# Expert loop of the MoE stage: separate token and row index tiles on GpSimd, and token gathers issued one group of experts ahead

A Trainium2 kernel in raw Bass, reviewed for correctness before it was run.

## The reference

~~~python
import jax, jax.numpy as jnp
from jax import lax
import numpy as np
D_MODEL = 1024
BATCH = 1
SEQ = 512
DEPTH = 1
CHUNK = 64
RMS_EPS = 1e-6
SSD_HEADS = 16
SSD_HEAD_DIM = 64
SSD_INNER = SSD_HEADS * SSD_HEAD_DIM
SSD_GROUPS = 2
SSD_STATE = 128
CONV_K = 4
CONV_DIM = SSD_INNER + 2 * SSD_GROUPS * SSD_STATE
ATTN_HEADS = 16
ATTN_KV_HEADS = 4
ATTN_HEAD_DIM = 64
ATTN_WIDTH = ATTN_HEADS * ATTN_HEAD_DIM
KV_WIDTH = ATTN_KV_HEADS * ATTN_HEAD_DIM
WINDOW = 128
WINDOW_CHUNKS = WINDOW // CHUNK
BAND = WINDOW_CHUNKS * CHUNK
N_BRANCH = 2
IN_SPLITS = (SSD_INNER, CONV_DIM, SSD_HEADS, ATTN_WIDTH, KV_WIDTH, KV_WIDTH, N_BRANCH * D_MODEL)
IN_WIDTH = SSD_INNER + CONV_DIM + SSD_HEADS + ATTN_WIDTH + 2 * KV_WIDTH + N_BRANCH * D_MODEL
N_EXPERTS = 64
TOP_K = 6
N_ROUTE_GROUPS = 8
TOPK_GROUPS = 4
EXPERT_FF = 256
SHARED_FF = 256
ROUTE_SCALE = 2.5
kernel_name = "hybrid_ssd_swa_moe_adaln_block"
def rms_norm(x, g):
    xf = x.astype(jnp.float32)
    y = xf * lax.rsqrt(jnp.mean(xf * xf, axis=-1, keepdims=True) + RMS_EPS)
    return (y * g.astype(jnp.float32)).astype(x.dtype)
def gated_rms_norm(y, z, g):
    u = (y * jax.nn.silu(z)).astype(jnp.float32)
    u = u.reshape(u.shape[:-1] + (SSD_GROUPS, SSD_INNER // SSD_GROUPS))
    u = u * lax.rsqrt(jnp.mean(u * u, axis=-1, keepdims=True) + RMS_EPS)
    return (u.reshape(y.shape) * g.astype(jnp.float32)).astype(y.dtype)
def causal_depthwise_conv(x, w, b):
    y = lax.conv_general_dilated(
        x, w[:, None, :].astype(x.dtype), window_strides=(1,),
        padding=[(CONV_K - 1, 0)], dimension_numbers=("NWC", "WIO", "NWC"),
        feature_group_count=x.shape[-1])
    return y + b
def ssd_chunked(xh, dt, a, bm, cm):
    bsz, t, h, p = xh.shape
    nc = t // CHUNK
    r = h // SSD_GROUPS
    x_dt = (xh.astype(jnp.float32) * dt[..., None]).reshape(bsz, nc, CHUNK, SSD_GROUPS, r, p)
    bc = bm.astype(jnp.float32).reshape(bsz, nc, CHUNK, SSD_GROUPS, SSD_STATE)
    cc = cm.astype(jnp.float32).reshape(bsz, nc, CHUNK, SSD_GROUPS, SSD_STATE)
    da = (dt * a).reshape(bsz, nc, CHUNK, SSD_GROUPS, r)
    da = jnp.transpose(da, (0, 3, 4, 1, 2))
    a_cs = jnp.cumsum(da, axis=-1)
    causal = jnp.tril(jnp.ones((CHUNK, CHUNK), dtype=bool))
    seg = a_cs[..., :, None] - a_cs[..., None, :]
    lmat = jnp.exp(jnp.where(causal, seg, -jnp.inf))
    cb = jnp.einsum("bclgn,bcsgn->bgcls", cc, bc)
    y_diag = jnp.einsum("bgrcls,bcsgrp->bclgrp", cb[:, :, None] * lmat, x_dt)
    decay_states = jnp.exp(a_cs[..., -1:] - a_cs)
    states = jnp.einsum("bclgn,bgrcl,bclgrp->bcgrpn", bc, decay_states, x_dt)
    chunk_decay = jnp.exp(a_cs[..., -1])
    def step(carry, inp):
        st, dec = inp
        return carry * dec[..., None, None] + st, carry
    init = jnp.zeros((bsz, SSD_GROUPS, r, p, SSD_STATE), jnp.float32)
    _, prev = lax.scan(step, init, (jnp.moveaxis(states, 1, 0), jnp.moveaxis(chunk_decay, -1, 0)))
    prev = jnp.moveaxis(prev, 0, 1)
    y_off = jnp.einsum("bclgn,bcgrpn,bgrcl->bclgrp", cc, prev, jnp.exp(a_cs))
    return (y_diag + y_off).reshape(bsz, t, h, p).astype(xh.dtype)
def alibi_slopes():
    return jnp.asarray(2.0 ** (-8.0 * np.arange(1, ATTN_HEADS + 1) / ATTN_HEADS), dtype=jnp.float32)
def banded_sink_attention(q, k, v, sinks):
    bsz, t, _, d = q.shape
    nc = t // CHUNK
    rep = ATTN_HEADS // ATTN_KV_HEADS
    qc = q.reshape(bsz, nc, CHUNK, ATTN_KV_HEADS, rep, d)
    pad = ((0, 0), (WINDOW_CHUNKS - 1, 0), (0, 0), (0, 0), (0, 0))
    kp = jnp.pad(k.reshape(bsz, nc, CHUNK, ATTN_KV_HEADS, d), pad)
    vp = jnp.pad(v.reshape(bsz, nc, CHUNK, ATTN_KV_HEADS, d), pad)
    kb = jnp.concatenate([kp[:, j:j + nc] for j in range(WINDOW_CHUNKS)], axis=2)
    vb = jnp.concatenate([vp[:, j:j + nc] for j in range(WINDOW_CHUNKS)], axis=2)
    scores = jnp.einsum("bclkrd,bcskd->bckrls", qc, kb).astype(jnp.float32) * (d ** -0.5)
    lpos = jnp.arange(CHUNK)[:, None] + (WINDOW_CHUNKS - 1) * CHUNK
    spos = jnp.arange(BAND)[None, :]
    dist = jnp.abs(lpos - spos).astype(jnp.float32)
    slopes = alibi_slopes().reshape(ATTN_KV_HEADS, rep)
    scores = scores - slopes[:, :, None, None] * dist
    key_chunk = jnp.arange(nc)[:, None] - (WINDOW_CHUNKS - 1) + (jnp.arange(BAND) // CHUNK)[None, :]
    valid = key_chunk >= 0
    scores = jnp.where(valid[None, :, None, None, None, :], scores, -jnp.inf)
    sink = sinks.astype(jnp.float32).reshape(ATTN_KV_HEADS, rep)[None, None, :, :, None, None]
    m = jnp.maximum(jnp.max(scores, axis=-1, keepdims=True), sink)
    pexp = jnp.exp(scores - m)
    probs = pexp / (jnp.sum(pexp, axis=-1, keepdims=True) + jnp.exp(sink - m))
    out = jnp.einsum("bckrls,bcskd->bclkrd", probs.astype(v.dtype), vb)
    return out.reshape(bsz, t, ATTN_WIDTH)
def moe_ffn(n, router_w, router_bias, e_gate, e_up, e_down, s_gate, s_up, s_down):
    tok = n.shape[0]
    scores = jax.nn.sigmoid((n @ router_w).astype(jnp.float32))
    biased = scores + router_bias.astype(jnp.float32)
    grouped = biased.reshape(tok, N_ROUTE_GROUPS, N_EXPERTS // N_ROUTE_GROUPS)
    group_score = jnp.sum(lax.top_k(grouped, 2)[0], axis=-1)
    _, gidx = lax.top_k(group_score, TOPK_GROUPS)
    gmask = jnp.sum(jax.nn.one_hot(gidx, N_ROUTE_GROUPS, dtype=jnp.float32), axis=-2) > 0
    emask = jnp.repeat(gmask, N_EXPERTS // N_ROUTE_GROUPS, axis=-1)
    _, eidx = lax.top_k(jnp.where(emask, biased, -jnp.inf), TOP_K)
    w = jnp.take_along_axis(scores, eidx, axis=-1)
    w = w / jnp.sum(w, axis=-1, keepdims=True) * ROUTE_SCALE
    combine = jnp.sum(jax.nn.one_hot(eidx, N_EXPERTS, dtype=jnp.float32) * w[..., None], axis=1)
    combine = combine.astype(n.dtype)
    out = (jax.nn.silu(n @ s_gate) * (n @ s_up)) @ s_down
    for e in range(N_EXPERTS):
        hid = jax.nn.silu(n @ e_gate[e]) * (n @ e_up[e])
        out = out + (hid @ e_down[e]) * combine[:, e:e + 1]
    return out
def setup_inputs(seed: int = 0) -> dict:
    key = jax.random.key(seed)
    ks = jax.random.split(key, 32)
    L, D = DEPTH, D_MODEL
    f32 = jnp.float32
    nrm = lambda k, shape, s: jax.random.normal(k, shape, f32) * s
    dt0 = jnp.exp(jax.random.uniform(ks[8], (L, SSD_HEADS), f32, np.log(1e-3), np.log(1e-1)))
    return {
        "x": nrm(ks[0], (BATCH, SEQ, D), 1.0),
        "c": nrm(ks[1], (BATCH, D), 1.0),
        "ada_w": nrm(ks[2], (L, D, 6 * D), 0.5 * D ** -0.5),
        "ada_b": nrm(ks[3], (L, 6 * D), 0.02),
        "norm1_g": 1.0 + nrm(ks[4], (L, D), 0.02),
        "w_in": nrm(ks[5], (L, D, IN_WIDTH), D ** -0.5),
        "conv_w": nrm(ks[6], (L, CONV_K, CONV_DIM), CONV_K ** -0.5),
        "conv_b": nrm(ks[7], (L, CONV_DIM), 0.02),
        "dt_bias": dt0 + jnp.log(-jnp.expm1(-dt0)),
        "a_log": jnp.log(jax.random.uniform(ks[9], (L, SSD_HEADS), f32, 1.0, 16.0)),
        "d_skip": 1.0 + nrm(ks[10], (L, SSD_HEADS), 0.1),
        "ssd_norm_g": 1.0 + nrm(ks[11], (L, SSD_INNER), 0.02),
        "attn_sinks": nrm(ks[12], (L, ATTN_HEADS), 0.5),
        "w_branch_ssd": nrm(ks[13], (L, SSD_INNER, D), SSD_INNER ** -0.5),
        "w_branch_attn": nrm(ks[14], (L, ATTN_WIDTH, D), ATTN_WIDTH ** -0.5),
        "w_out": nrm(ks[15], (L, D, D), D ** -0.5),
        "norm2_g": 1.0 + nrm(ks[16], (L, D), 0.02),
        "router_w": nrm(ks[17], (L, D, N_EXPERTS), D ** -0.5),
        "router_bias": nrm(ks[18], (L, N_EXPERTS), 0.01),
        "exp_w_gate": nrm(ks[19], (L, N_EXPERTS, D, EXPERT_FF), D ** -0.5),
        "exp_w_up": nrm(ks[20], (L, N_EXPERTS, D, EXPERT_FF), D ** -0.5),
        "exp_w_down": nrm(ks[21], (L, N_EXPERTS, EXPERT_FF, D), EXPERT_FF ** -0.5),
        "sh_w_gate": nrm(ks[22], (L, D, SHARED_FF), D ** -0.5),
        "sh_w_up": nrm(ks[23], (L, D, SHARED_FF), D ** -0.5),
        "sh_w_down": nrm(ks[24], (L, SHARED_FF, D), SHARED_FF ** -0.5),
        "final_g": 1.0 + nrm(ks[25], (D,), 0.02),
    }
def reference(x, c, ada_w, ada_b, norm1_g, w_in, conv_w, conv_b, dt_bias, a_log, d_skip,
              ssd_norm_g, attn_sinks, w_branch_ssd, w_branch_attn, w_out, norm2_g, router_w,
              router_bias, exp_w_gate, exp_w_up, exp_w_down, sh_w_gate, sh_w_up, sh_w_down, final_g):
    bsz, t, d = x.shape
    split_idx = [int(v) for v in np.cumsum(IN_SPLITS)[:-1]]
    h = x
    for i in range(DEPTH):
        mod = jax.nn.silu(c) @ ada_w[i] + ada_b[i]
        sh1, sc1, g1, sh2, sc2, g2 = [m[:, None, :] for m in jnp.split(mod, 6, axis=-1)]
        n1 = rms_norm(h, norm1_g[i]) * (1.0 + sc1) + sh1
        proj = n1 @ w_in[i]
        z, xbc, dt_raw, q, k, v, gate_logits = jnp.split(proj, split_idx, axis=-1)
        xbc = jax.nn.silu(causal_depthwise_conv(xbc, conv_w[i], conv_b[i]))
        xs, bm, cm = jnp.split(xbc, [SSD_INNER, SSD_INNER + SSD_GROUPS * SSD_STATE], axis=-1)
        dt = jax.nn.softplus((dt_raw + dt_bias[i]).astype(jnp.float32))
        a = -jnp.exp(a_log[i].astype(jnp.float32))
        xh = xs.reshape(bsz, t, SSD_HEADS, SSD_HEAD_DIM)
        y = ssd_chunked(xh, dt, a,
                        bm.reshape(bsz, t, SSD_GROUPS, SSD_STATE),
                        cm.reshape(bsz, t, SSD_GROUPS, SSD_STATE))
        y = (y + d_skip[i][None, None, :, None] * xh).reshape(bsz, t, SSD_INNER)
        ssd_branch = gated_rms_norm(y, z, ssd_norm_g[i]) @ w_branch_ssd[i]
        att = banded_sink_attention(q.reshape(bsz, t, ATTN_HEADS, ATTN_HEAD_DIM),
                                    k.reshape(bsz, t, ATTN_KV_HEADS, ATTN_HEAD_DIM),
                                    v.reshape(bsz, t, ATTN_KV_HEADS, ATTN_HEAD_DIM),
                                    attn_sinks[i])
        attn_branch = att @ w_branch_attn[i]
        gates = jax.nn.sigmoid(gate_logits).reshape(bsz, t, N_BRANCH, d)
        merged = gates[:, :, 0] * ssd_branch + gates[:, :, 1] * attn_branch
        h = h + g1 * (merged @ w_out[i])
        n2 = rms_norm(h, norm2_g[i]) * (1.0 + sc2) + sh2
        ff = moe_ffn(n2.reshape(bsz * t, d), router_w[i], router_bias[i], exp_w_gate[i],
                     exp_w_up[i], exp_w_down[i], sh_w_gate[i], sh_w_up[i], sh_w_down[i])
        h = h + g2 * ff.reshape(bsz, t, d)
    return rms_norm(h, final_g)
_drawn_inputs = setup_inputs
def setup_inputs(seed=0):
    import zlib
    import numpy as np
    out = dict(_drawn_inputs(seed))
    spreads = {}
    factors = {'norm1_g': 3.068,
     'conv_b': 3.757,
     'ssd_norm_g': 10.93,
     'attn_sinks': 36.648,
     'final_g': 22.302,
     'd_skip': 34.236,
     'norm2_g': 3.753}
    for name, (base, spread) in spreads.items():
        noise = np.random.default_rng([zlib.crc32(name.encode()), seed]).standard_normal(out[name].shape)
        drawn = base * np.exp(spread * noise) if base else spread * noise
        out[name] = __import__('jax').numpy.asarray(drawn.astype(out[name].dtype))
    for name, factor in factors.items():
        out[name] = (out[name] * factor).astype(out[name].dtype)
    return out
~~~

## The kernel before

This version passed the check below.

Parts that the change does not touch are left out, as marked.

~~~python
from contextlib import ExitStack
import concourse.bass as bass
from concourse import mybir
ALU = mybir.AluOpType
ACT = mybir.ActivationFunctionType
AX = mybir.AxisListType
F32 = mybir.dt.float32
U32 = mybir.dt.uint32
I32 = mybir.dt.int32
P = 128
SEQ = 512
D = 1024
T = SEQ // P
KC = D // P
EPS = 1e-6
HEADS = 16
HD = 64
GROUPS = 2
HG = HEADS // GROUPS
STATE = 128
XBC = D + 2 * GROUPS * STATE
NXBC = XBC // P
TAPS = 4
KV = 4
CHUNK = 64
NCH = SEQ // CHUNK
PAIRS = HEADS // 2
BANK = 512
OFF_Z = 0
OFF_XBC = D
OFF_DT = OFF_XBC + XBC
OFF_Q = OFF_DT + HEADS
OFF_K = OFF_Q + D
OFF_V = OFF_K + KV * HD
OFF_G = OFF_V + KV * HD
NE = 64
TOPK = 6
RGROUPS = 8
TOPG = 4
FF = 256
ROUTE_SCALE = 2.5
WB = 256
RING = 4
def mixer(nc, a, keep):
# ... lines 45 to 59 left out
    BLK_Z = XBC // WB
    BLK_Q = BLK_Z + D // WB
    BLK_K = BLK_Q + D // WB
    BLK_V = BLK_K + 1
    BLK_M = BLK_V + 1
    BLK_OUT = BLK_M + 4 * (D // WB)
    JOB_DT = 0
    JOB_XBC = 1
    JOB_Z = JOB_XBC + NXBC
    JOB_Q = JOB_Z + T * (D // WB)
    JOB_K = JOB_Q + PAIRS
    JOB_V = JOB_K + 2
    JOBS = JOB_V + T
    fills = iter(range(JOB_Q, JOBS))
    FILL = [[next(fills) for _ in range(2 if g in (0, 9) else 1)] for g in range(3 * T)]
    NVEC = 15
    NLATE = 4 * KC
    with ExitStack() as ctx:
        def sb(name, shape):
            return ctx.enter_context(nc.sbuf_tensor(name, shape, F32))
        def sem(name):
            return ctx.enter_context(nc.semaphore(name))
# ... lines 82 to 113 left out
        ps = ctx.enter_context(nc.psum_tensor("ps", [P, 8, BANK], F32))
        def flat(ap):
            return ap.rearrange("p a b -> p (a b)")
        xn = u = h
# ... lines 118 to 137 left out
        ex = small[:, 96:144]
        def heads(ap):
            return ap.rearrange("p (h d) -> p h d", d=HD)
        def over(ap, n):
            return ap.unsqueeze(2).broadcast_to([ap.shape[0], ap.shape[1], n])
        uss = sb("uss", [P, GROUPS])
# ... lines 144 to 276 left out
        def _(act):
# ... lines 278 to 307 left out
            for k in range(0, KC, 2):
                act.wait_ge(xT_ready, k + 1)
                act.activation(n1T[:, k, :], ps[:, 2 + k % 4, :], ACT.Identity, bias=B1[:, k:k + 1],
                               scale=A1[:, k:k + 1]).then_inc(n1_act, 1)
# ... lines 312 to 403 left out
        def _(dve):
# ... lines 405 to 412 left out
            for t in range(T):
                dve.tensor_scalar(xn[:, t, :], xn[:, t, :], rs[:, t:t + 1], None, ALU.mult).then_inc(normed, 1)
            dve.wait_ge(silc_done, 1)
            for k in range(KC):
# ... lines 417 to 433 left out
            for k in range(1, KC, 2):
                dve.wait_ge(xT_ready, k + 1)
                dve.tensor_scalar(n1T[:, k, :], ps[:, 2 + k % 4, :], A1[:, k:k + 1], B1[:, k:k + 1],
                                  ALU.mult, ALU.add).then_inc(n1_dve, 1)
            dve.wait_ge(a_exp, 1)
            chain(dve.tensor_scalar(dtb[:, 3:4], dtb[:, 2:3], -1.0, None, ALU.mult))
            dve.wait_ge(proj_ready, JOB_DT + 1)
            dve.tensor_scalar(dtw[0], ps[0:HEADS, JOB_DT, :], dtb[:, 0:1], None, ALU.add).then_inc(dt_biased, 1)
            dve.wait_ge(dt_exp, 1)
            e, s, s2, p, relu = dtw[2], dtw[1], dtw[3], dtw[4], dtw[5]
# ... lines 444 to 452 left out
            chain(dve.scalar_tensor_tensor(out=dtw[0], in0=p, scalar=2.0, in1=relu, op0=ALU.mult, op1=ALU.add))
            dve.tensor_scalar(dtw[1], dtw[0], dtb[:, 3:4], None, ALU.mult).then_inc(dtT_done, 1)
            dve.wait_ge(const_step, 4)
            for j in range(NXBC):
# ... lines 457 to 471 left out
            for t in range(T):
# ... lines 473 to 518 left out
                for g in range(GROUPS):
                    ins = dve.tensor_scalar(u[:, t, BANK * g:BANK * g + BANK], u[:, t, BANK * g:BANK * g + BANK],
                                            urs[:, g:g + 1], None, ALU.mult)
                ins.then_inc(u_done, 1)
                dve.wait_ge(uT_ready, t + 1)
# ... lines 524 to 526 left out
            def scores(c):
                s0 = CHUNK if c == 0 else 0
                dve.wait_ge(s_ready, c + 1)
                if c >= 2:
                    dve.wait_ge(pT_ready, c - 1)
                S = prob[:, c % 2, :, s0:]
# ... lines 533 to 538 left out
                dve.tensor_tensor(dsink[:, c % 2, :], sinkc[:, :], mx[:, c % 2, :], ALU.subtract)
                dve.tensor_scalar(nmx[:, c % 2, :], mx[:, c % 2, :], -1.0, None, ALU.mult).then_inc(nmx_done, 1)
            def weights(c):
                s0 = CHUNK if c == 0 else 0
                dve.wait_ge(exp_done, c + 1)
                chain(dve.tensor_tensor(den[:, c % 2, :], rsum[:, c % 2, :], esink[:, c % 2, :], ALU.add))
# ... lines 545 to 554 left out
            for i in range(D // WB):
# ... lines 556 to 565 left out
                if i == 1:
# ... lines 567 to 571 left out
                    chain(dve.tensor_tensor(mod2[:, 0, :], ps[:, 4, 8:16], ab[3], ALU.add))
                    chain(dve.tensor_scalar(mod2[:, 0, :], mod2[:, 0, :], 1.0, None, ALU.add))
                    dve.tensor_tensor(mod2[:, 0, :], mod2[:, 0, :], n2g, ALU.mult).then_inc(late_read, 1)
            dve.wait_ge(late_read, 1)
# ... lines 576 to 585 left out
        def _(pe):
# ... lines 587 to 589 left out
            def turn_x(k):
                for t in range(T):
                    pe.wait_ge(normed, t + 1)
                    if k >= 4 and t == 0:
                        pe.wait_ge(n1_dve if k % 2 else n1_act, k // 2 - 1)
                    ins = pe.transpose(ps[:, 2 + k % 4, P * t:P * t + P],
                                       xn[:, t, :].rearrange("p (f k) -> p k f", k=KC)[:, k, :], ident[:, :])
                ins.then_inc(xT_ready, 1)
            for k in range(4):
                turn_x(k)
# ... lines 600 to 608 left out
            def block_in(n):
                pe.wait_ge(w_slot[n % RING], 16 * (n // RING + 1))
                return ring[:, n % RING, :, :]
            def bank_for(n):
                if n >= 2:
                    pe.wait_ge(*bank_read(n - 2))
                return ps[:, n % 2, :]
            def bank_read(n):
                if n < JOB_XBC:
                    return dt_biased, 1
                if n < JOB_Z:
                    return raw_done, n - JOB_XBC + 1
                return proj_read[n % 2], (n - JOB_Z - (n - JOB_Z) % 2) // 2 + 1
            def features(n, w, lo):
                bank = bank_for(n)
                for k in range(KC):
                    ins = pe.matmul(bank, w[:, k, lo:lo + P], n1T[:, k, :], start=(k == 0), stop=(k == KC - 1))
                ins.then_inc(proj_ready, 1)
                return ins
            def tokens(n, w, t):
                bank = bank_for(n)
# ... lines 630 to 652 left out
            def fill(n):
                if n < JOB_K:
                    m = n - JOB_Q
                    features(n, block_in(BLK_Q + m // 2), P * (m % 2))
                elif n < JOB_V:
                    features(n, block_in(BLK_K), P * (n - JOB_K))
                else:
                    tokens(n, block_in(BLK_V), n - JOB_V)
            def turn_tile(t):
                rows = slice(P * t, P * t + P)
                if t == 0:
                    pe.wait_ge(xbc_done, NXBC)
                    pe.wait_ge(dtok_done, 1)
                else:
                    pe.wait_ge(uT_done, t)
                    pe.wait_ge(y_read, t)
# ... lines 669 to 729 left out
            def qk(c):
                if c == 0:
                    pe.wait_ge(*bank_read(JOBS - 2))
                    pe.wait_ge(*bank_read(JOBS - 1))
                    pe.wait_ge(uT_done, T)
                elif c == 1:
                    pe.wait_ge(y_read, T)
                else:
                    pe.wait_ge(s_read, c - 1)
                s0 = CHUNK if c == 0 else 0
                for j in range(PAIRS):
                    for half in range(2):
# ... lines 742 to 747 left out
            def turn_weights(c):
                s0 = CHUNK if c == 0 else 0
                pe.wait_ge(prob_done, c + 1)
                if c >= 1:
                    pe.wait_ge(pT_done, c)
                else:
                    pe.wait_ge(y_read, T)
                for j in range(PAIRS):
# ... lines 756 to 758 left out
            def values(c):
                nk = CHUNK if c == 0 else P
                v = v_even[0:nk, 0 if c == 0 else (c - 1) // 2, :] if c == 0 or c % 2 else v_odd[:, c // 2 - 1, :]
                pe.wait_ge(pT_done, c + 1)
                if c >= 2:
# ... lines 764 to 778 left out
            for i in range(D // WB):
                for b in range(4):
                    w = block_in(BLK_M + 4 * i + b)
                    src = (n1T, uT, n1T, attT)[b]
                    for jj in range(2):
                        if i >= 1:
                            pe.wait_ge(g_read if b % 2 else g_sig, 4 * (i - 1) + 2 * (b // 2) + jj + 1)
                        for k in range(KC):
                            ins = pe.matmul(ps[:, 4 * jj + b, :], w[:, k, P * jj:P * jj + P], src[:, k, :],
# ... lines 788 to 805 left out
            pe.wait_ge(g_read, 16)
            pe.wait_ge(merged_done, KC)
            for n in range(T * (D // WB)):
                b, t = n // T, n % T
                w = block_in(BLK_OUT + b)
                if n >= 8:
                    pe.wait_ge(o_read, n - 7)
                for k in range(KC):
                    ins = pe.matmul(ps[:, n % 8, 0:WB], mergedT[:, k, P * t:P * t + P], w[:, k, :],
                                    start=(k == 0), stop=(k == KC - 1))
                ins.then_inc(o_ready, 1)
def moe(nc, a, keep):
    h, g2_row, mod2 = keep["h"], keep["g2_row"], keep["mod2"]
    ident, ones, tri, mhalf = keep["ident"], keep["ones"], keep["tri"], keep["mhalf"]
    A2, B2 = mod2[:, 0, :], mod2[:, 1, :]
    U = 4
    GROUPS_OF_E = NE // U
    NROW = SEQ * TOPK
    NONE = 65536.0
    w_gate = a["exp_w_gate"][0].rearrange("e (p k) f -> e p k f", k=KC)
    w_up = a["exp_w_up"][0].rearrange("e (p k) f -> e p k f", k=KC)
    w_down = a["exp_w_down"][0].rearrange("e (p j) d -> e p j d", j=2)
    norm_d = nc.dram_tensor("norm_rows", [SEQ, D], F32, kind="Internal").ap()
    list_d = nc.dram_tensor("token_lists", [SEQ * NE, 4], F32, kind="Internal").ap()
    rows_d = nc.dram_tensor("expert_rows", [NROW, D], F32, kind="Internal").ap()
    out_v = a["out"][0].rearrange("(t p) d -> p t d", p=P)
    with ExitStack() as ctx:
        def sb(name, shape, dt=F32):
            return ctx.enter_context(nc.sbuf_tensor(name, shape, dt))
        def sem(name):
            return ctx.enter_context(nc.semaphore(name))
        gu_w = sb("gu_w", [P, U, 2, KC, FF])
        dn_w = sb("dn_w", [P, U, 2, D])
        hn = sb("hn", [P, T, D])
        n2T = sb("n2T", [P, KC, SEQ])
        xs = sb("xs", [P, U, D])
        xsT = sb("xsT", [P, 2, KC, P])
        gated = sb("gated", [P, 2, FF])
        hid = sb("hid", [P, FF])
        hidT = sb("hidT", [P, 2, P])
        ys = sb("ys", [P, U, D])
        lists = sb("lists", [P, 4 * NE, 4])
        idx = sb("idx", [P, U, 2], U32)
        wgt = sb("wgt", [P, U])
        r_w = sb("r_w", [P, KC, NE])
        r_b = sb("r_b", [P, NE])
        fin_g = sb("fin_g", [P, D])
        ys_flat = ys[:, :, :].rearrange("p u d -> p (u d)")
        n = T * TOPK * NE
        oh = ys_flat[:, 0:n].rearrange("p (t k e) -> p t k e", t=T, k=TOPK)
        tmp = ys_flat[:, n:2 * n].rearrange("p (t k e) -> p t k e", t=T, k=TOPK)
        n *= 2
        score, biased, sel = (ys_flat[:, n + T * NE * i:n + T * NE * (i + 1)].rearrange("p (t e) -> p t e", t=T)
                              for i in range(3))
        top2 = ys_flat[:, n + 3 * T * NE:n + 4 * T * NE].rearrange("p (r w) -> p r w", w=8)
        blank = xsT[:, 0, :, :].rearrange("p k c -> p (k c)")
        logT = xsT[0:NE, 1, 0:4, :].rearrange("p k c -> p (k c)")
        cmp = xsT[:, 1, 4:6, :].rearrange("p k (t g h) -> p (k t) g h", t=2, g=RGROUPS)
        eq = xsT[:, 1, 6:8, :].rearrange("p k (t g h) -> p (k t) g h", t=2, g=RGROUPS)
        low = sb("low", [P, RGROUPS, RGROUPS])
        strict = sb("strict", [P, P])
        iota_e = sb("iota_e", [P, NE])
        gs = sb("gs", [P, T, RGROUPS])
        top8 = sb("top8", [P, T, 8])
        ind = sb("ind", [P, T, 8], U32)
        indf = sb("indf", [P, T, 8])
        s6 = sb("s6", [P, T, TOPK])
        p6 = sb("p6", [P, T, TOPK])
        slot = sb("slot", [P, T, TOPK], U32)
        pay = sb("pay", [P, T, TOPK, 4])
        sums = sb("sums", [P, 32])
        more_groups = sb("more_groups", [P, 1], I32)
        ps = ctx.enter_context(nc.psum_tensor("ps2", [P, 8, BANK], F32))
        shy = hn
        def flat(ap):
            return ap.rearrange("p a b -> p (a b)")
        const_step, const = sem("c2_step"), sem("c2")
        small_in, shared_in, fin_in = sem("small_in"), sem("shared_in"), sem("fin_in")
        squares2, mean2, root2, hn_done, hn_out = sem("squares2"), sem("mean2"), sem("root2"), sem("hn_done"), sem("hn_out")
        hT_ready, n2_act, n2_dve = sem("hT_ready"), sem("n2_act"), sem("n2_dve")
        log_ready, logT_done, logt_ready, score_done = sem("log_ready"), sem("logT_done"), sem("logt_ready"), sem("score_done")
        step = sem("dve_step2")
        sel_done, pos_ready, pos_read = sem("sel_done"), sem("pos_ready"), sem("pos_read")
        blank_out, pay_done, listed, lists_in, count_done = sem("blank_out"), sem("pay_done"), sem("listed"), sem("lists_in"), sem("count_done")
        sgu_ready, sgate_done, shid_done, sht_ready, shT_done, sy_ready, sy_done = (
            sem("sgu_ready"), sem("sgate_done"), sem("shid_done"), sem("sht_ready"), sem("shT_done"), sem("sy_ready"), sem("sy_done"))
        w_in = [sem(f"ew_in{u}") for u in range(U)]
        idx_done = sem("idx_done")
        gathered = [sem(f"gathered{u}") for u in range(U)]
        scattered = [sem(f"scattered{u}") for u in range(U)]
        xT_ready, xT_act, xT_dve = sem("exT_ready"), sem("exT_act"), sem("exT_dve")
        gu_ready, gate_done, hid_done = sem("gu_ready"), sem("gate_done"), sem("hid_done")
        ht_ready, hT_done, y_ready, y_act, y_dve = sem("ht_ready"), sem("hidT_done"), sem("ey_ready"), sem("ey_act"), sem("ey_dve")
        rows_in = [sem(f"rows_in{t}") for t in range(T)]
        fsq_in, fsq_done, fmean, froot, fin_done, stored = sem("fsq_in"), sem("fsq_done"), sem("fmean"), sem("froot"), sem("fin_done"), sem("stored")
        block = ctx.enter_context(nc.Block())
        def expert_loop(eng, count, body):
            body(0, True, False)
            with eng.Fori(1, count - 1) as j:
                body(j, False, False)
            body(count - 1, False, True)
        def load_count(eng):
            eng.wait_ge(count_done, 1)
            return eng.value_load(more_groups[0:1, 0:1], min_val=0, max_val=3 * GROUPS_OF_E) + GROUPS_OF_E
        @block.sync
        def _(sp):
            sp.dma_start(r_w[:, :, :], a["router_w"][0].rearrange("(p k) e -> p k e", k=KC)).then_inc(small_in, 16)
            sp.dma_start(r_b[:, :], a["router_bias"][0:1, :].broadcast_to([P, NE])).then_inc(small_in, 16)
            sp.dma_start(gu_w[:, U - 1, 0, :, :], a["sh_w_gate"][0].rearrange("(p k) f -> p k f", k=KC)).then_inc(shared_in, 16)
            sp.dma_start(gu_w[:, U - 1, 1, :, :], a["sh_w_up"][0].rearrange("(p k) f -> p k f", k=KC)).then_inc(shared_in, 16)
            sp.dma_start(dn_w[:, U - 1, :, :], a["sh_w_down"][0].rearrange("(p j) d -> p j d", j=2)).then_inc(shared_in, 16)
            def load(e, u):
                for dst, src in ((gu_w[:, u, 0, :, :], w_gate), (gu_w[:, u, 1, :, :], w_up), (dn_w[:, u, :, :], w_down)):
                    row = src[e] if isinstance(e, int) else src[bass.ds(e, 1)].rearrange("o p k f -> (o p) k f")
                    sp.dma_start(dst, row).then_inc(w_in[u], 16)
            for u in range(U - 1):
                load(u, u)
            sp.wait_ge(hn_done, T)
            sp.dma_start(norm_d.rearrange("(t p) d -> p t d", p=P), hn[:, :, :]).then_inc(hn_out, 16)
            sp.dma_start(fin_g[:, :], a["final_g"].rearrange("(o d) -> o d", o=1).broadcast_to([P, D])).then_inc(fin_in, 16)
            sp.wait_ge(sy_ready, T)
            load(U - 1, U - 1)
            count = load_count(sp)
            def loads(j, first, last):
                experts = [(j & (GROUPS_OF_E - 1)) * U + u for u in range(U)]
                sp.to_reg(experts[0])
                for u in range(U):
                    sp.wait_ge(y_ready, (j - 1) * U + u + 1)
                    load(experts[u], u)
            with sp.Fori(1, count) as j:
                loads(j, False, False)
            all_blocks, all_rows = count * U, count * 16
            sp.to_reg(all_blocks), sp.to_reg(all_rows)
            for u in range(U):
                sp.wait_ge(scattered[u], all_rows)
            sp.wait_ge(y_ready, all_blocks)
            for t in range(T):
                dst = gu_w[:, t, :, :, :].rearrange("p a k f -> p (a k f)")
                for half in range(2):
                    v = rows_d.rearrange("(t p k) d -> p t (k d)", p=P, k=TOPK)[:, t, :]
                    if half == 0:
                        sp.dma_start(dst, v[:, 0:4 * D]).then_inc(rows_in[t], 16)
                    else:
                        sp.dma_start(flat(dn_w[:, t, :, :]), v[:, 4 * D:]).then_inc(rows_in[t], 16)
            for t in range(T):
                sp.wait_ge(fin_done, t + 1)
                sp.dma_start(out_v[:, t, :], h[:, t, :]).then_inc(stored, 16)
            sp.wait_ge(stored, 16 * T)
        @block.gpsimd
        def _(pool):
            pool.memset(low[:, :, :], 1.0).then_inc(const_step, 1)
            pool.memset(blank[:, :], 0.0).then_inc(const_step, 1)
            pool.memset(pay[:, :, :, :], 0.0).then_inc(const_step, 1)
            pool.memset(xs[:, :, :], 0.0).then_inc(const_step, 1)
            pool.iota(iota_e[:, :], [[1, NE]], base=0, channel_multiplier=0,
                      allow_small_or_imprecise_dtypes=True).then_inc(const, 1)
            pool.wait_ge(const_step, 4)
            pool.affine_select(out=low[:, :, :], in_=low[:, :, :], compare_op=ALU.is_gt, fill=0.0,
                               base=0, pattern=[[1, RGROUPS], [-1, RGROUPS]], channel_multiplier=0).then_inc(const, 1)
            pool.tensor_tensor(strict[:, :], tri[:, :], ident[:, :], ALU.subtract).then_inc(const, 1)
            for w in (0, 2):
                pool.iota(blank[:, :].rearrange("p (r w) -> p r w", w=4)[:, :, w], [[0, SEQ * NE // P]], base=int(NONE),
                          channel_multiplier=0, allow_small_or_imprecise_dtypes=True).then_inc(const, 1)
            pool.iota(pay[:, :, :, 0], [[P, T], [0, TOPK]], base=0, channel_multiplier=1,
                      allow_small_or_imprecise_dtypes=True).then_inc(const, 1)
            pool.iota(pay[:, :, :, 2], [[P * TOPK, T], [1, TOPK]], base=0, channel_multiplier=TOPK,
                      allow_small_or_imprecise_dtypes=True).then_inc(const, 1)
            pool.wait_ge(mean2, 1)
            pool.tensor_tensor(sums[:, 0:T], sums[:, 0:T], mhalf[:, 0:T], ALU.pow).then_inc(root2, 1)
            pool.wait_ge(blank_out, 16)
            pool.wait_ge(pay_done, 1)
            for t in range(T):
                for k in range(TOPK):
                    pool.indirect_dma_start(
                        out=list_d[:, :], out_offset=bass.IndirectOffsetOnAxis(ap=slot[:, t, k:k + 1], axis=0),
                        in_=pay[:, t, k, :], in_offset=None, bounds_check=SEQ * NE - 1, oob_is_err=False)\
                        .then_inc(listed, 16)
            pool.wait_ge(listed, 16 * T * TOPK)
            pool.dma_start(lists[:, :, :].rearrange("p (r e) w -> p r (e w)", r=4),
                           list_d.rearrange("(r p e) w -> p r (e w)", r=4, p=P)).then_inc(lists_in, 16)
            pool.wait_ge(lists_in, 16)
            count = load_count(pool)
            last_token, last_row = pool.to_reg(SEQ - 1), pool.to_reg(NROW - 1)
            def scatter(j, u):
                halves = j * U + u + 1
                pool.to_reg(halves)
                pool.wait_ge(lists_in, 16)
                pool.wait_ge(y_act, halves)
                pool.wait_ge(y_dve, halves)
                pool.indirect_dma_start(
                    out=rows_d[:, :], out_offset=bass.IndirectOffsetOnAxis(ap=idx[:, u, 1:2], axis=0),
                    in_=ys[:, u, :], in_offset=None, bounds_check=last_row, oob_is_err=False).then_inc(scattered[u], 16)
            def group(j, first, last):
                for u in range(U):
                    if not first:
                        pool.wait_ge(scattered[u], j * 16)
                        pool.wait_ge(hid_done, (j - 1) * U + u + 1)
                        pool.wait_ge(xT_ready, (j - 1) * U + u + 1)
                    entry = lists[:, bass.ds(j * U + u, 1), :].rearrange("p o w -> p (o w)") if not first else lists[:, u, :]
                    pool.tensor_copy(idx[:, u, :], entry[:, 0:3:2]).then_inc(idx_done, 1)
                    pool.tensor_copy(wgt[:, u:u + 1], entry[:, 1:2]).then_inc(idx_done, 1)
                    copied = (j * U + u + 1) * 2
                    pool.to_reg(copied)
                    pool.wait_ge(hn_out, 16)
                    pool.wait_ge(idx_done, copied)
                    pool.indirect_dma_start(
                        out=xs[:, u, :], out_offset=None, in_=norm_d[:, :],
                        in_offset=bass.IndirectOffsetOnAxis(ap=idx[:, u, 0:1], axis=0),
                        bounds_check=last_token, oob_is_err=False).then_inc(gathered[u], 16)
                    if u >= 2:
                        scatter(j, u - 2)
                    elif not first:
                        scatter(j - 1, u + 2)
            expert_loop(pool, count, group)
            for u in (2, 3):
                scatter(count - 1, u)
            for t in range(T):
                pool.wait_ge(fmean, t + 1)
                pool.tensor_tensor(sums[:, 8 + t:9 + t], sums[:, 8 + t:9 + t], mhalf[:, 0:1], ALU.pow).then_inc(froot, 1)
        @block.scalar
        def _(act):
            for t in range(T):
                act.activation(n2T[:, 2 * t:2 * t + 2, :].rearrange("p k c -> p (k c)"), h[:, t, :], ACT.Square, accum_out=sums[:, t:t + 1]).then_inc(squares2, 1)
            act.wait_ge(const, 5)
            act.dma_start(list_d.rearrange("(p r) w -> p (r w)", p=P), blank[:, :]).then_inc(blank_out, 16)
            for k in range(0, KC, 2):
                act.wait_ge(hT_ready, k + 1)
                act.activation(n2T[:, k, :], ps[:, k % 4, :], ACT.Identity, bias=B2[:, k:k + 1],
                               scale=A2[:, k:k + 1]).then_inc(n2_act, 1)
            act.wait_ge(logt_ready, 1)
            act.activation(score[:, :, :].rearrange("p t e -> p (t e)"), ps[:, 5, 0:T * NE], ACT.Sigmoid).then_inc(score_done, 1)
            def shared_gate(t):
                act.wait_ge(sgu_ready, t + 1)
                if t >= 2:
                    act.wait_ge(shid_done, t - 1)
                act.activation(gated[:, t % 2, :], ps[:, 6 + t % 2, 0:FF], ACT.Silu).then_inc(sgate_done, 1)
            def shared_hT(t):
                act.wait_ge(sht_ready, t + 1)
                act.activation(flat(hidT[:, :, :]), ps[:, 4, 0:2 * P], ACT.Copy).then_inc(shT_done, 1)
            def shared_y(t):
                if t == 0:
                    act.wait_ge(hn_out, 16)
                act.wait_ge(sy_ready, t + 1)
                act.activation(shy[:, t, :], flat(ps[:, 2 * (t % 2):2 * (t % 2) + 2, :]), ACT.Copy).then_inc(sy_done, 1)
            shared_gate(0)
            shared_gate(1)
            for t in range(T):
                shared_hT(t)
                if t + 2 < T:
                    shared_gate(t + 2)
                shared_y(t)
            count = load_count(act)
            def turn_in(i, u):
                act.wait_ge(xT_ready, i + 1)
                for k in range(4):
                    ins = act.activation(xsT[:, u % 2, k, :], ps[:, 0, P * k:P * k + P], ACT.Identity,
                                         bias=B2[:, k:k + 1], scale=A2[:, k:k + 1])
                ins.then_inc(xT_act, 1)
            def half_y(j, u, first):
                if not first:
                    act.wait_ge(scattered[u], j * 16)
                act.wait_ge(y_ready, j * U + u + 1)
                act.activation(ys[:, u, 0:BANK], ps[:, 5, :], ACT.Copy).then_inc(y_act, 1)
            def group(j, first, last):
                for u in range(U):
                    i = j * U + u
                    act.wait_ge(gu_ready, i + 1)
                    act.activation(gated[:, u % 2, :], ps[:, 2 + u % 2, 0:FF], ACT.Silu).then_inc(gate_done, 1)
                    if not (last and u == U - 1):
                        turn_in(i + 1, u + 1)
                    if u >= 1:
                        half_y(j, u - 1, first)
                    elif not first:
                        half_y(j - 1, U - 1, False)
                    act.wait_ge(ht_ready, i + 1)
                    act.activation(flat(hidT[:, :, :]), ps[:, 4, 0:2 * P], ACT.Copy).then_inc(hT_done, 1)
            turn_in(0, 0)
            expert_loop(act, count, group)
            half_y(count - 1, U - 1, False)
            for t in range(T):
                act.wait_ge(fsq_in, t + 1)
                act.activation(ys[:, t, :], h[:, t, :], ACT.Square, accum_out=sums[:, 8 + t:9 + t]).then_inc(fsq_done, 1)
        @block.vector
        def _(dve):
# ... lines 1090 to 1097 left out
            for t in range(T):
                dve.tensor_scalar(hn[:, t, :], h[:, t, :], sums[:, t:t + 1], None, ALU.mult).then_inc(hn_done, 1)
            for k in range(1, KC, 2):
                dve.wait_ge(hT_ready, k + 1)
# ... lines 1102 to 1121 left out
            chain(dve.tensor_reduce(gs[:, :, :], cmp[:, :, :, :], AX.X, ALU.add))
            chain(dve.tensor_scalar(gs[:, :, :], gs[:, :, :], float(TOPG), None, ALU.is_lt))
            chain(dve.tensor_scalar(gs[:, :, :], gs[:, :, :], 1e30, -1e30, ALU.mult, ALU.add))
            b4 = biased[:, :, :].rearrange("p t (g e) -> p t g e", g=RGROUPS)
# ... lines 1126 to 1171 left out
            for t in range(T):
                shared_hid(t)
            count = load_count(dve)
            def turn_in(i, u):
                dve.wait_ge(xT_ready, i + 1)
                for k in range(4, KC):
                    ins = dve.tensor_scalar(xsT[:, u % 2, k, :], ps[:, 1, P * (k - 4):P * (k - 4) + P],
                                            A2[:, k:k + 1], B2[:, k:k + 1], ALU.mult, ALU.add)
                ins.then_inc(xT_dve, 1)
            def half_y(j, u, first):
                if not first:
                    dve.wait_ge(scattered[u], j * 16)
                dve.wait_ge(y_ready, j * U + u + 1)
                dve.tensor_copy(ys[:, u, BANK:], ps[:, 6, :]).then_inc(y_dve, 1)
            def group(j, first, last):
                for u in range(U):
                    i = j * U + u
                    dve.wait_ge(gate_done, i + 1)
                    dve.scalar_tensor_tensor(out=hid[:, :], in0=ps[:, 2 + u % 2, FF:2 * FF], scalar=wgt[:, u:u + 1],
                                             in1=gated[:, u % 2, :], op0=ALU.mult, op1=ALU.mult).then_inc(hid_done, 1)
                    if not (last and u == U - 1):
                        turn_in(i + 1, u + 1)
                    if u >= 1:
                        half_y(j, u - 1, first)
                    elif not first:
                        half_y(j - 1, U - 1, False)
            turn_in(0, 0)
            expert_loop(dve, count, group)
            half_y(count - 1, U - 1, False)
            dve.wait_ge(fin_in, 16)
            for t in range(T):
# ... lines 1203 to 1206 left out
                for k in range(TOPK):
                    row = first4[:, D * k:D * k + D] if k < 4 else last2[:, D * (k - 4):D * (k - 4) + D]
                    chain(dve.tensor_tensor(shy[:, t, :], shy[:, t, :], row, ALU.add))
                chain(dve.tensor_tensor(shy[:, t, :], shy[:, t, :], g2_row[:, :], ALU.mult))
                dve.tensor_tensor(h[:, t, :], h[:, t, :], shy[:, t, :], ALU.add).then_inc(fsq_in, 1)
# ... lines 1212 to 1217 left out
        def _(pe):
            for k in range(KC):
                if k >= 4:
                    pe.wait_ge(n2_dve if k % 2 else n2_act, k // 2 - 1)
                for t in range(T):
                    pe.wait_ge(hn_done, t + 1)
# ... lines 1224 to 1262 left out
            for t in range(T):
                for tt in range(t + 1):
                    pe.matmul(ps[:, 5, T * NE + NE * t:T * NE + NE * t + NE], strict[:, :] if tt == t else ones[:, :],
                              sel[:, tt, :], start=(tt == 0), stop=(tt == t))
            for t in range(T):
                ins = pe.matmul(ps[:, 5, 0:NE], ones[:, :], sel[:, t, :], start=(t == 0), stop=(t == T - 1))
            ins.then_inc(pos_ready, 1)
            for t in range(T):
                shared_down(t)
                if t + 2 < T:
                    shared_gu(t + 2)
            count = load_count(pe)
            def turn_in(j, u):
                pe.wait_ge(gathered[u], (j + 1) * 16)
                for k in range(KC):
                    ins = pe.transpose(ps[:, k // 4, P * (k % 4):P * (k % 4) + P],
                                       xs[:, u, :].rearrange("p (f k) -> p k f", k=KC)[:, k, :], ident[:, :])
                ins.then_inc(xT_ready, 1)
            def down(j, u, first):
                i = j * U + u
                pe.wait_ge(hT_done, i + 1)
                if not (first and u == 0):
                    pe.wait_ge(y_act, i)
                    pe.wait_ge(y_dve, i)
# ... lines 1287 to 1290 left out
                ins.then_inc(y_ready, 1)
            def group(j, first, last):
                for u in range(U):
                    i = j * U + u
                    pe.wait_ge(w_in[u], (j + 1) * 48)
                    pe.wait_ge(xT_act, i + 1)
                    pe.wait_ge(xT_dve, i + 1)
                    if not (first and u < 2):
                        pe.wait_ge(hid_done, i - 1)
                    for k in range(KC):
                        ins = pe.matmul(ps[:, 2 + u % 2, :], xsT[:, u % 2, k, :], gu_w[:, u, :, k, :],
                                        start=(k == 0), stop=(k == KC - 1))
                    ins.then_inc(gu_ready, 1)
                    if u < U - 1:
                        turn_in(j, u + 1)
                    elif not last:
                        turn_in(j + 1, 0)
                    if u >= 1:
                        down(j, u - 1, first)
                    elif not first:
                        down(j - 1, U - 1, False)
                    pe.wait_ge(hid_done, i + 1)
                    for jj in range(2):
                        ins = pe.transpose(ps[:, 4, P * jj:P * jj + P], hid[:, :].rearrange("p (f j) -> p j f", j=2)[:, jj, :],
# ... lines 1315 to 1317 left out
            turn_in(0, 0)
            expert_loop(pe, count, group)
            down(count - 1, U - 1, False)
KEEP = {
    "h": [P, T, D],
# ... lines 1323 to 1329 left out
def hybrid_ssd_swa_moe_adaln_block(nc, a):
    with ExitStack() as ctx:
        keep = {name: ctx.enter_context(nc.sbuf_tensor(f"keep_{name}", shape, F32)) for name, shape in KEEP.items()}
        mixer(nc, a, keep)
        moe(nc, a, keep)
INPUTS = ["x", "c", "ada_w", "ada_b", "norm1_g", "w_in", "conv_w", "conv_b", "dt_bias", "a_log", "d_skip",
          "ssd_norm_g", "attn_sinks", "w_branch_ssd", "w_branch_attn", "w_out", "norm2_g", "router_w",
          "router_bias", "exp_w_gate", "exp_w_up", "exp_w_down", "sh_w_gate", "sh_w_up", "sh_w_down", "final_g"]
def kernel(**inputs):
    import numpy as np
    import concourse.bacc as bacc
    from concourse.bass_utils import run_bass_kernel_spmd
    nc = bacc.Bacc("TRN2", target_bir_lowering=False, num_devices=1)
    arrays, a = {}, {}
    for name in INPUTS:
        array = np.ascontiguousarray(inputs[name])
        arrays[f"in_{name}_dram"] = array
        a[name] = nc.dram_tensor(f"in_{name}_dram", array.shape, mybir.dt.from_np(array.dtype), kind="ExternalInput").ap()
    a["out"] = nc.dram_tensor("out_0_dram", (1, SEQ, D), F32, kind="ExternalOutput").ap()
# ... lines 1349 to 1352 left out
~~~

## The change

The GpSimd program of the expert loop should fetch the token rows of group j+1 while group j is still being computed, so that TensorE does not wait for a gather at the head of each group. The shared `idx` tile, which held both the gather index and the scatter index, becomes two tiles, `token` and `row`, so that the next gather index can be written while the current scatter still needs its own. `gather(j, u)` waits only for the readers of `xs`, `token` and `wgt`. `scatter(j, u, first)` copies its row index itself, and the first group's gathers are issued before the loop.

~~~diff
--- before.py
+++ after.py
@@ -844,9 +844,10 @@
         hid = sb("hid", [P, FF])
         hidT = sb("hidT", [P, 2, P])
         ys = sb("ys", [P, U, D])
         lists = sb("lists", [P, 4 * NE, 4])
-        idx = sb("idx", [P, U, 2], U32)
+        token = sb("token", [P, U], U32)
+        row = sb("row", [P, U], U32)
         wgt = sb("wgt", [P, U])
         r_w = sb("r_w", [P, KC, NE])
         r_b = sb("r_b", [P, NE])
         fin_g = sb("fin_g", [P, D])
@@ -889,9 +890,9 @@
         blank_out, pay_done, listed, lists_in, count_done = sem("blank_out"), sem("pay_done"), sem("listed"), sem("lists_in"), sem("count_done")
         sgu_ready, sgate_done, shid_done, sht_ready, shT_done, sy_ready, sy_done = (
             sem("sgu_ready"), sem("sgate_done"), sem("shid_done"), sem("sht_ready"), sem("shT_done"), sem("sy_ready"), sem("sy_done"))
         w_in = [sem(f"ew_in{u}") for u in range(U)]
-        idx_done = sem("idx_done")
+        token_done, row_done = sem("token_done"), sem("row_done")
         gathered = [sem(f"gathered{u}") for u in range(U)]
         scattered = [sem(f"scattered{u}") for u in range(U)]
         xT_ready, xT_act, xT_dve = sem("exT_ready"), sem("exT_act"), sem("exT_dve")
         gu_ready, gate_done, hid_done = sem("gu_ready"), sem("gate_done"), sem("hid_done")
@@ -985,41 +986,51 @@
                            list_d.rearrange("(r p e) w -> p r (e w)", r=4, p=P)).then_inc(lists_in, 16)
             pool.wait_ge(lists_in, 16)
             count = load_count(pool)
             last_token, last_row = pool.to_reg(SEQ - 1), pool.to_reg(NROW - 1)
-            def scatter(j, u):
+            def entry(j, u):
+                return lists[:, j * U + u, :] if isinstance(j, int) else \
+                    lists[:, bass.ds(j * U + u, 1), :].rearrange("p o w -> p (o w)")
+            def gather(j, u):
+                if not (isinstance(j, int) and j == 0):
+                    pool.wait_ge(xT_ready, (j - 1) * U + u + 1)
+                    pool.wait_ge(hid_done, (j - 1) * U + u + 1)
+                pool.tensor_copy(token[:, u:u + 1], entry(j, u)[:, 0:1]).then_inc(token_done, 1)
+                pool.tensor_copy(wgt[:, u:u + 1], entry(j, u)[:, 1:2]).then_inc(token_done, 1)
+                copied = (j * U + u + 1) * 2
+                if isinstance(j, int):
+                    pool.wait_ge(token_done, copied)
+                else:
+                    pool.to_reg(copied)
+                    pool.wait_ge(hn_out, 16)
+                    pool.wait_ge(token_done, copied)
+                pool.indirect_dma_start(
+                    out=xs[:, u, :], out_offset=None, in_=norm_d[:, :],
+                    in_offset=bass.IndirectOffsetOnAxis(ap=token[:, u:u + 1], axis=0),
+                    bounds_check=last_token, oob_is_err=False).then_inc(gathered[u], 16)
+            def scatter(j, u, first):
+                if not first:
+                    pool.wait_ge(scattered[u], j * 16)
+                pool.tensor_copy(row[:, u:u + 1], entry(j, u)[:, 2:3]).then_inc(row_done, 1)
                 halves = j * U + u + 1
-                pool.to_reg(halves)
+                if not first:
+                    pool.to_reg(halves)
                 pool.wait_ge(lists_in, 16)
+                pool.wait_ge(row_done, halves)
                 pool.wait_ge(y_act, halves)
                 pool.wait_ge(y_dve, halves)
                 pool.indirect_dma_start(
-                    out=rows_d[:, :], out_offset=bass.IndirectOffsetOnAxis(ap=idx[:, u, 1:2], axis=0),
+                    out=rows_d[:, :], out_offset=bass.IndirectOffsetOnAxis(ap=row[:, u:u + 1], axis=0),
                     in_=ys[:, u, :], in_offset=None, bounds_check=last_row, oob_is_err=False).then_inc(scattered[u], 16)
             def group(j, first, last):
                 for u in range(U):
-                    if not first:
-                        pool.wait_ge(scattered[u], j * 16)
-                        pool.wait_ge(hid_done, (j - 1) * U + u + 1)
-                        pool.wait_ge(xT_ready, (j - 1) * U + u + 1)
-                    entry = lists[:, bass.ds(j * U + u, 1), :].rearrange("p o w -> p (o w)") if not first else lists[:, u, :]
-                    pool.tensor_copy(idx[:, u, :], entry[:, 0:3:2]).then_inc(idx_done, 1)
-                    pool.tensor_copy(wgt[:, u:u + 1], entry[:, 1:2]).then_inc(idx_done, 1)
-                    copied = (j * U + u + 1) * 2
-                    pool.to_reg(copied)
-                    pool.wait_ge(hn_out, 16)
-                    pool.wait_ge(idx_done, copied)
-                    pool.indirect_dma_start(
-                        out=xs[:, u, :], out_offset=None, in_=norm_d[:, :],
-                        in_offset=bass.IndirectOffsetOnAxis(ap=idx[:, u, 0:1], axis=0),
-                        bounds_check=last_token, oob_is_err=False).then_inc(gathered[u], 16)
-                    if u >= 2:
-                        scatter(j, u - 2)
-                    elif not first:
-                        scatter(j - 1, u + 2)
+                    if not last:
+                        gather(j + 1, u)
+                    scatter(j, u, first)
+            pool.wait_ge(hn_out, 16)
+            for u in range(U):
+                gather(0, u)
             expert_loop(pool, count, group)
-            for u in (2, 3):
-                scatter(count - 1, u)
             for t in range(T):
                 pool.wait_ge(fmean, t + 1)
                 pool.tensor_tensor(sums[:, 8 + t:9 + t], sums[:, 8 + t:9 + t], mhalf[:, 0:1], ALU.pow).then_inc(froot, 1)
         @block.scalar
~~~

## The check

The check is the build for the chip, then a run in the instruction-level simulator with its race detector on. The run must end, and the outputs must be finite and agree with the reference within bounds. The ways it can end:

A. it passes
B. a data race: two accesses to the same memory (SBUF, PSUM or DRAM) that nothing orders, a PSUM bank conflict among them
C. a semaphore race: a wait that different increments can meet, or an increment or clear that is not ordered with a wait and can change what the wait sees
D. deadlock or hang: instructions wait on each other for ever, whether the build finds the cycle, the simulator stops, or the run times out
E. NaN or inf turns up in an output or on the way
F. wrong values: finite, but they differ from the reference by more than the check allows
G. a read of memory that was never written or still holds another tile's data, or an access out of bounds
H. the build refuses the kernel: no space, an operand or instruction that the hardware rules do not allow, or a check of the builder such as low-precision accumulation
I. the chip stops the program with an error

## The review, before the run

The risk lies in GpSimd running a group ahead with single-buffered `xs`, `token`, `wgt`, `row` and `ys`.

**`xs[:, u]`.** `gather(j+1, u)` overwrites it while group j is current. Its wait becomes `xT_ready >= j*U+u+1`. PE adds one per `turn_in`, on the last transpose, in block order, so block (j, u) has been read. `gather(0, u)` follows the memset through `pool.wait_ge(const_step, 4)`.

**`token[:, u]`.** The gather DMA reads it. PE increments `xT_ready` only after `pe.wait_ge(gathered[u], (j + 1) * 16)`, so the old DMA has finished before the rewrite. The same chain keeps two gathers from sharing `gathered[u]` in flight.

**`wgt[:, u]`.** DVE reads it for `hid`. The rewrite waits for `hid_done >= j*U+u+1`. In the other direction, both copies increment `token_done` and the gather is issued only after `copied`. The order then runs through `gathered`, `xT_ready`, `xT_act`, `gu_ready` and `gate_done` to DVE.

**`row[:, u]`.** The rewrite follows `pool.wait_ge(scattered[u], j * 16)`, so scatter (j-1, u) is complete. The DMA follows `row_done >= j*U+u+1`, exactly one increment per scatter in program order.

**`ys[:, u]`.** `half_y` still waits for `scattered[u] >= j*16` on ACT and DVE. The scatter still waits for `y_act` and `y_dve`.

**Counts.**
- `token_done`: gather (0, u) waits for 2(u+1) and gather (1, u) for 2(4+u+1). These are the totals so far, so no partial set can satisfy a wait.
- Gathers: four before the loop, then groups 0 to count-2 issue 1 to count-1. That gives count per slot and nothing past the end, since `if not last` guards it.
- Scatters: one per (j, u), so `scattered[u]` reaches count*16, which SP awaits. The old trailing scatters for u = 2, 3 are now inside `group`.

**Deadlock.** The tightest point is `scatter(j, 3)`, which blocks GpSimd until y(j, 3).
- PE produces that in step (j+1, 0), after `turn_in(j+1, 1)`. It needs gathers (j+1, 0) and (j+1, 1), both issued earlier, at steps u = 0 and 1.
- Weights for (j+1, 0) need only y(j, 0).
- ACT's `half_y(j, 3)` needs `scattered[3] >= j*16`, from the previous group.
- `scatter(j, 2)` needs y(j, 2), which follows `turn_in(j+1, 0)`; that gather is also out.
- In the last group PE, ACT and DVE finish u = 3 after their loops, without help from GpSimd.

**Lost ordering.** Gathers no longer wait for the previous scatter. The reuse of `xsT`, PSUM banks 0 to 3 and `hid` is guarded by `gu_ready`, `xT_act`, `xT_dve`, `hid_done` and `ht_ready`, none of which relied on that wait.

**DRAM.** `norm_d` is written once, and `pool.wait_ge(hn_out, 16)` precedes the first gather. `lists` is read-only after `lists_in`.

**Indices.** The largest count is 64. The loop's last j is count-2, so `entry(j+1, u)` reaches 63*4+3 = 255 of 256. This place deserves the least trust: a builder that took the loop bound as inclusive (j = 63) would see 259 and object, where the old `j*U+u` stopped at 255. The half-open meaning of `Fori(1, count - 1)` gives 255.

**Names and types.** `row` is also a local in `load` and in the DVE body; neither rebinds the tile that `scatter` uses. `isinstance(j, int)` is true only for 0 and 1. The [P, 1] uint32 offsets have the form already used with `slot`.

**Space.** Two 16-byte tiles replace one of 32 bytes, and there is one more semaphore, roughly 70 in this stage. A few more register expressions per trip should fit.

**Numerics.** The same values are copied. Padding entries carry weight 0 and out-of-range indices, and unwritten `xs` rows hold zeros or older finite rows.

Chances: A 88%, B 3%, C 1%, D 2%, E 0.5%, F 1.5%, G 1%, H 2.5%, I 0.5%.

Forecast: A

## The result

The version passed the check.

## Why

The run shows that the kernel builds, ends, trips no race report and agrees with the reference. The reasons come from the printed code.

**Split index tile.** In `group`, `gather(j + 1, u)` stands before `scatter(j, u, first)`. With the old shared `idx` and its copy `entry[:, 0:3:2]`, the gather would have put block (j+1, u)'s row index where scatter (j, u) still had to read its own. Now `scatter` copies `row[:, u:u + 1]` itself. That copy follows `pool.wait_ge(scattered[u], j * 16)`, so the previous scatter of the slot has finished reading `row`, and its DMA follows `pool.wait_ge(row_done, halves)`. Without the `scattered` wait, the copy could race with a scatter still in flight.

**`xs`, `token` and `wgt`.** The gather for block (j+1, u) waits for `xT_ready` and `hid_done` at j\*4+u+1. PE raises `xT_ready` after transposing `xs[:, u, :]`, and only after its own wait on `gathered[u]`. One wait therefore proves that the old gather finished (`token` read, `xs` written, `gathered[u]` settled) and that `xs` was read. `hid_done` proves that DVE has read `wgt`. With `hid_done` dropped, nothing printed would hold gather (1, 0)'s `wgt` copy behind DVE's read; the later gathers would lean on the `y_dve` wait of the scatter before them, whose increment comes after that read in DVE's program order.

**Copies before the DMA.** Each gather adds two to `token_done`. Gather (0, 3) waits for 8, gather (1, 0) for 10, gather (1, 3) for 16, each the full total so far. Had `wgt` stopped incrementing while the factor 2 stayed, the first gather would wait for 2 and see 1.

**Progress.** In GpSimd's order, in every group but the last, gather (j+1, 0) stands two steps before scatter (j, 2), and gather (j+1, 1) two steps before scatter (j, 3).
- Scatter (j, 2) needs `down(j, 2)`, which PE runs in step (j, 3) after `turn_in(j + 1, 0)`. That waits for gather (j+1, 0), already issued.
- Scatter (j, 3) needs `down(j, 3)`, which PE runs after `turn_in(j + 1, 1)`. That waits for gather (j+1, 1), already issued.

Had all four scatters been placed ahead of the four gathers, scatter (j, 2) would wait for a y that needs gather (j+1, 0), further down the same program, and the kernel would hang (not run).

**End of the loop.** `if not last` stops the gathers at group count-1. Four gathers precede the loop, and groups 0 to count-2 issue the rest, so each slot has count gathers and count scatters. SP's wait for `all_rows` = count\*16 is met, and the two trailing scatters are no longer needed. The largest count is 48+16 = 64; the last trip of `Fori` has j = 62 at most, so `entry` reaches 63\*4+3 = 255 of 256.

**First use.** `pool.wait_ge(hn_out, 16)` now stands before the four first gathers, so `norm_d` is complete. The static path for gathers into groups 0 and 1 carries no `hn_out` wait of its own and relies on that line.

**Not settled.** Parts of PE's `down` and of the DVE program are left out above, so the claims on them rest on their printed waits and on the pass. The speed gained is not shown. Nor does the pass say which counts between 16 and 64 the inputs reached.

## On a chip

No chip run is shown. The Trainium skill's page on debugging hangs names too many descriptors in the Pool queue's carveout as a cause of hangs, and this version can hold more row gathers in flight there at once; whether that matters on silicon is open. The code does put a semaphore wait between each index copy and the DMA that reads it, so it does not rely on the order of GpSimd instructions for that.

## The review in hindsight

The review forecast a pass and was right. The deciding step was the deadlock count: it placed `scatter(j, 3)` against PE's `down` in step (j+1, 0), found `turn_in(j+1, 1)` in front of it, and checked that gathers (j+1, 0) and (j+1, 1) come earlier in GpSimd's program. Together with the observation that one `xT_ready` wait covers both `token` and `gathered[u]`, this closed the main risks of running a group ahead.

One flaw is real but small. It named the inclusive or half-open end of `Fori(1, count - 1)` as the place of least trust and closed it by stating the meaning. Unchanged code closes it: `expert_loop` calls `body(count - 1, False, True)` after the loop, so an inclusive end would have run the last group twice in the version that passed.

It also passed over why the tile was split at all: the gather for j+1 stands before the scatter for j in the same slot.

## What to carry to other kernels

When a load is moved one trip ahead, list every tile that its setup code writes, and ask which older consumer of the same slot has not run yet; a tile shared by an early and a late consumer can be split or given a second buffer, or the late consumer's part left out of the early copy. Then write out the engine's own order and check, for each blocking wait, that whatever the other engines need to satisfy it was issued earlier in that order. Recount increments per slot with the prologue and the skipped last trip included. On GpSimd, keep a semaphore wait between the copy that makes an index and the DMA that uses it.
